# A change to a kernel

A Trainium2 kernel in Tile. Each change is traced through the code before it is run; then its result is given, and at the end why.

## The inputs

From the reference program:

~~~python
D_MODEL = 2048
BATCH = 1
SEQ = 256
DEPTH = 1
EPS = 1e-6
GLA_HEADS = 8
GLA_DV = D_MODEL // 2 // GLA_HEADS
GLA_DK = GLA_DV // 2
GLA_GATE_RANK = 16
GLA_GATE_NORMALIZER = 16.0
GLA_CHUNK = 64
MOBA_HEADS = 8
MOBA_HEAD_DIM = D_MODEL // 2 // MOBA_HEADS
MOBA_BLOCK = 256
MOBA_TOPK = 3
MOBA_QCHUNK = 32
ROPE_THETA = 500000.0
ROPE_DIMS = MOBA_HEAD_DIM // 4
PEER_HEADS = 8
PEER_N_KEYS = 128
PEER_N_EXPERTS = PEER_N_KEYS * PEER_N_KEYS
PEER_QUERY_DIM = 256
PEER_TOPK = 16
PEER_TOKEN_CHUNK = 128
IN_SPLITS = (GLA_HEADS * GLA_DK, GLA_HEADS * GLA_DK, GLA_HEADS * GLA_DV, GLA_HEADS * GLA_DV, GLA_GATE_RANK,
             MOBA_HEADS * MOBA_HEAD_DIM, MOBA_HEADS * MOBA_HEAD_DIM, MOBA_HEADS * MOBA_HEAD_DIM)
IN_WIDTH = sum(IN_SPLITS)
MIX_WIDTH = GLA_HEADS * GLA_DV + MOBA_HEADS * MOBA_HEAD_DIM
kernel_name = "hybrid_gla_moba_peer_adaln"
_drawn_inputs = setup_inputs
def setup_inputs(seed: int = 0) -> dict:
    key = jax.random.key(seed)
    ks = jax.random.split(key, 16)
    D = D_MODEL
    nrm = lambda k, shape, s: jax.random.normal(k, shape, jnp.float32) * s
    return {
        "x": nrm(ks[0], (BATCH, SEQ, D), 1.0),
        "c": nrm(ks[1], (BATCH, D), 1.0),
        "positions": jnp.broadcast_to(jnp.arange(SEQ, dtype=jnp.int32)[None, :], (BATCH, SEQ)),
        "w_ada": nrm(ks[2], (D, 6 * D), 0.5 * D ** -0.5),
        "b_ada": nrm(ks[3], (6 * D,), 0.01),
        "norm1_g": 1.0 + nrm(ks[4], (D,), 0.02),
        "w_in": nrm(ks[5], (D, IN_WIDTH), D ** -0.5),
        "gla_w_a2": nrm(ks[6], (GLA_GATE_RANK, GLA_HEADS * GLA_DK), GLA_GATE_RANK ** -0.5),
        "gla_b_a": nrm(ks[7], (GLA_HEADS * GLA_DK,), 0.1),
        "gla_norm_g": 1.0 + nrm(ks[8], (GLA_DV,), 0.02),
        "moba_q_norm_g": 1.0 + nrm(ks[9], (MOBA_HEAD_DIM,), 0.02),
        "moba_k_norm_g": 1.0 + nrm(ks[10], (MOBA_HEAD_DIM,), 0.02),
        "w_out": nrm(ks[11], (MIX_WIDTH, D), MIX_WIDTH ** -0.5),
        "norm2_g": 1.0 + nrm(ks[12], (D,), 0.02),
        "peer_w_q": nrm(ks[13], (D, PEER_HEADS * PEER_QUERY_DIM), D ** -0.5),
        "peer_sub_keys": nrm(ks[14], (PEER_HEADS, 2, PEER_N_KEYS, PEER_QUERY_DIM // 2), (PEER_QUERY_DIM // 2) ** -0.5),
        "peer_u": nrm(jax.random.fold_in(ks[15], 0), (PEER_N_EXPERTS, D), D ** -0.5),
        "peer_v": nrm(jax.random.fold_in(ks[15], 1), (PEER_N_EXPERTS, D), 1.0),
    }
def setup_inputs(seed=0):
    import zlib
    import numpy as np
    out = dict(_drawn_inputs(seed))
    spreads = {}
    factors = {'norm1_g': 3.979,
     'gla_b_a': 3.576,
     'gla_norm_g': 16.518,
     'moba_q_norm_g': 23.573,
     'moba_k_norm_g': 8.0,
     'norm2_g': 8.0}
    for name, (base, spread) in spreads.items():
        noise = np.random.default_rng([zlib.crc32(name.encode()), seed]).standard_normal(out[name].shape)
        drawn = base * np.exp(spread * noise) if base else spread * noise
        out[name] = __import__('jax').numpy.asarray(drawn.astype(out[name].dtype))
    for name, factor in factors.items():
        out[name] = (out[name] * factor).astype(out[name].dtype)
    return out
~~~

## The kernel

This version passes the check below.

~~~python
import math
from contextlib import ExitStack
import numpy as np
import concourse.bass as bass
import concourse.tile as tile
from concourse import mybir
from concourse._compat import with_exitstack
F32 = mybir.dt.float32
F32R = mybir.dt.float32r
F16 = mybir.dt.float16
I32 = mybir.dt.int32
U32 = mybir.dt.uint32
AF = mybir.ActivationFunctionType
OP = mybir.AluOpType
AX = mybir.AxisListType
PSUM = bass.MemoryType.PSUM
D = 2048
T = 256
KB = D // 128
EPS = 1e-6
NJ = 128
GJ = 16
AHEAD = 12
GATE_SCALE = 4096.0
NEG = -3.0e38
MASKED = -1.0e30
def _pieces(value, bits, n):
    out, rest = [], value
    for _ in range(n - 1):
        e = math.floor(math.log2(abs(rest)))
        step = 2.0 ** (e - bits + 1)
        p = math.trunc(rest / step) * step
        out.append(p)
        rest -= p
    out.append(float(np.float32(rest)))
    return out
@with_exitstack
def hybrid_layer(ctx, tc, x, c, pos, w_ada, b_cols, n1g, w_in, w_ga, wa2, ba, gla_g, q_g, k_g,
                 w_out, n2g, w_q, keys, u, v, out, dbg=None):
    nc = tc.nc
    V, S, G, P = nc.vector, nc.scalar, nc.gpsimd, nc.tensor
    consts = ctx.enter_context(tc.tile_pool(name="consts", bufs=1))
    hTp = ctx.enter_context(tc.tile_pool(name="hTp", bufs=6))
    def dump(name, ap):
        if dbg and name in dbg:
            nc.sync.dma_start(out=dbg[name], in_=ap)
    def const(shape, dtype, name):
        return consts.tile(shape, dtype, name=name)
    ccol = const([128, KB], F32, "ccol")
    nc.sync.dma_start(out=ccol, in_=c)
    jp = const([128, 128], F32, "jp")
    G.iota(jp, pattern=[[1, 128]], base=0, channel_multiplier=-1, allow_small_or_imprecise_dtypes=True)
    ident = const([128, 128], F32, "ident")
    V.tensor_scalar(ident, jp, 0.0, None, op0=OP.is_equal)
    ones = const([128, 128], F32, "ones")
    V.memset(ones, 1.0)
    io128 = const([128, 128], F16, "io128")
    G.iota(io128, pattern=[[1, 128]], base=0, channel_multiplier=0, allow_small_or_imprecise_dtypes=True)
    io16 = const([128, 16], F32, "io16")
    G.iota(io16, pattern=[[1, 16]], base=0, channel_multiplier=0, allow_small_or_imprecise_dtypes=True)
    nhalf = const([128, 16], F32, "nhalf")
    V.memset(nhalf, -0.5)
    bcol = const([128, 96], F32, "bcol")
    nc.sync.dma_start(out=bcol, in_=b_cols)
    ncol = const([128, 2, KB], F32, "ncol")
    nc.sync.dma_start(out=ncol[:, 0], in_=n1g)
    nc.sync.dma_start(out=ncol[:, 1], in_=n2g)
    mod = const([128, 96], F32, "mod")
    acol = const([128, 2, KB], F32, "acol")
    posi = const([128, 2], I32, "posi")
    nc.sync.dma_start(out=posi, in_=pos)
    def load(src, pool):
        raw = pool.tile([128, 2048], F32, name="raw")
        nc.sync.dma_start(out=raw, in_=src)
        return raw
    def rstd_of(pool, ss, n, width, tag):
        r = pool.tile([128, n], F32, name=tag, tag=tag)
        G.tensor_scalar(r, ss, 1.0 / width, EPS, op0=OP.mult, op1=OP.add)
        G.tensor_tensor(r, r, nhalf[:, :n], op=OP.pow)
        return r
    def mm3(ps, lh, ll, rh, rl, start, stop):
        P.matmul(ps, lh, rh, start=start, stop=False)
        P.matmul(ps, lh, rl, start=False, stop=False)
        P.matmul(ps, ll, rh, start=False, stop=stop)
    sc = const([128, KB], F32, "sc")
    S.activation(sc, ccol, AF.Exp, scale=-1.0)
    V.tensor_scalar(sc, sc, 1.0, None, op0=OP.add)
    V.reciprocal(sc, sc)
    V.tensor_tensor(sc, sc, ccol, op=OP.mult)
    def ada_chunk(ch, alloc, pool, psum, tag):
        acc = alloc([128, 512], "ada_acc")
        for b in range(4):
            raw = load(w_ada[ch, b], pool)
            for k in range(4):
                kb = 4 * b + k
                w = raw[:, 512 * k:512 * (k + 1)]
                if kb == 0:
                    V.tensor_scalar(acc, w, sc[:, 0:1], None, op0=OP.mult)
                else:
                    V.scalar_tensor_tensor(acc, w, sc[:, kb:kb + 1], acc, op0=OP.mult, op1=OP.add)
        ps = psum.tile([128, 512], F32, name="ada_ps", tag=tag, bufs=1)
        with tc.high_priority():
            for k in range(4):
                P.matmul(ps[:, k:k + 1], acc[:, 128 * k:128 * (k + 1)], ones[:, 0:1], start=True, stop=True)
            V.tensor_tensor(mod[:, 4 * ch:4 * ch + 4], ps[:, 0:4], bcol[:, 4 * ch:4 * ch + 4], op=OP.add)
    def split(raw, hlp, eng):
        parts = []
        for hf in range(2):
            t = hlp.tile([128, 2, 1024], F32R, name="hl")
            r = raw[:, 1024 * hf:1024 * (hf + 1)]
            S.activation(t[:, 0], r, AF.Copy)
            eng.tensor_tensor(t[:, 1], r, t[:, 0].bitcast(F32), op=OP.subtract)
            parts.append(t)
        return parts
    def modulated(q, zT4, which):
        full = w4([128, 4, T], "full")
        for k in range(4):
            kb = 4 * q + k
            V.tensor_scalar(full[:, k], zT4[:, k], acol[:, which, kb:kb + 1],
                            mod[:, 48 * which + kb:48 * which + kb + 1], op0=OP.mult, op1=OP.add)
        t = hTp.tile([128, 2, 4, T], F32R, name="hT")
        S.activation(t[:, 0], full, AF.Copy)
        V.tensor_tensor(t[:, 1], full, t[:, 0].bitcast(F32), op=OP.subtract)
        return t
    def a_cols(which, q):
        V.scalar_tensor_tensor(acol[:, which, 4 * q:4 * q + 4], mod[:, 48 * which + 16 + 4 * q:48 * which + 20 + 4 * q],
                               1.0, ncol[:, which, 4 * q:4 * q + 4], op0=OP.add, op1=OP.mult)
    front = ExitStack()
    rawp = front.enter_context(tc.tile_pool(name="rawp", bufs=3))
    adap = front.enter_context(tc.tile_pool(name="adap", bufs=2))
    hlp = front.enter_context(tc.tile_pool(name="hl1", bufs=4))
    pj = front.enter_context(tc.tile_pool(name="pj", bufs=6))
    wk = front.enter_context(tc.tile_pool(name="wk", bufs=2))
    c1 = front.enter_context(tc.tile_pool(name="c1", bufs=1))
    psA = front.enter_context(tc.tile_pool(name="psA", bufs=2, space=PSUM))
    def w4(shape, name, dtype=F32):
        return wk.tile(shape, dtype, name=name, tag="w4", bufs=3)
    def w2(shape, name, dtype=F32):
        return wk.tile(shape, dtype, name=name, tag="w2", bufs=4)
    def wa(shape, name):
        return wk.tile(shape, F32, name=name, tag="wa", bufs=1)
    def mm_ps(name="mm"):
        return psA.tile([128, 512], F32, name=name, tag="mm", bufs=3)
    def tp_ps(name="tp"):
        return psA.tile([128, 512], F32, name=name, tag="tp", bufs=2)
    def at_ps(name="at"):
        return psA.tile([128, 512], F32, name=name, tag="at", bufs=2)
    def big(name):
        return pj.tile([128, 2048], F32, name=name, tag="pj")
    def early(name):
        return hTp.tile([128, 2048], F32, name=name, tag="hT")
    xs = []
    for tt in range(2):
        xt = early(f"x{tt}")
        S.dma_start(out=xt, in_=x[128 * tt:128 * (tt + 1)])
        xs.append(xt)
    for tt in range(2):
        ss = wk.tile([128, 2], F32, name="ssh")
        for hf in range(2):
            S.activation(w4([128, 1024], "sq"), xs[tt][:, 1024 * hf:1024 * (hf + 1)], AF.Square, accum_out=ss[:, hf:hf + 1])
        V.tensor_tensor(ss[:, 0:1], ss[:, 0:1], ss[:, 1:2], op=OP.add)
        r = rstd_of(wk, ss[:, 0:1], 1, D, "rs")
        S.activation(xs[tt], xs[tt], AF.Copy, scale=r)
    zTt = [early("zTa"), early("zTb")]
    for p2 in range(8):
        ps = tp_ps()
        for k in range(2):
            for tt in range(2):
                kb = 2 * p2 + k
                P.transpose(ps[:, 256 * k + 128 * tt:256 * k + 128 * (tt + 1)], xs[tt][:, 128 * kb:128 * (kb + 1)], ident)
        S.activation(zTt[p2 // 4][:, 512 * (p2 % 4):512 * (p2 % 4 + 1)], ps, AF.Copy)
    def first_h(q):
        ada_chunk(q, wa, adap, psA, "sm")
        ada_chunk(4 + q, wa, adap, psA, "sm")
        a_cols(0, q)
        zT4 = zTt[q // 2][:, 1024 * (q % 2):1024 * (q % 2 + 1)].rearrange("p (k t) -> p k t", k=4)
        return modulated(q, zT4, 0)
    h1 = first_h(0)
    wa2t = c1.tile([32, 512], F32, name="wa2t")
    S.dma_start(out=wa2t[0:16], in_=wa2)
    S.dma_start(out=wa2t[16:17], in_=ba)
    glag = c1.tile([128, 128], F32, name="glag")
    S.dma_start(out=glag, in_=bass.AP(tensor=gla_g.tensor, offset=gla_g.offset, ap=[[0, 128], [1, 128]]))
    qkg = c1.tile([128, 2, 128], F32, name="qkg")
    S.dma_start(out=qkg[:, 0], in_=bass.AP(tensor=q_g.tensor, offset=q_g.offset, ap=[[0, 128], [1, 128]]))
    S.dma_start(out=qkg[:, 1], in_=bass.AP(tensor=k_g.tensor, offset=k_g.offset, ap=[[0, 128], [1, 128]]))
    wga = w2([128, KB * 16], "wga")
    S.dma_start(out=wga, in_=w_ga)
    cmask = c1.tile([128, 128], F32, name="cmask")
    V.tensor_scalar(cmask, jp, 0.0, MASKED, op0=OP.is_gt, op1=OP.mult)
    low = c1.tile([128, 128], F32, name="low")
    V.tensor_scalar(low, jp, 0.0, 0.0625, op0=OP.is_ge, op1=OP.mult)
    V.memset(low[0:64, 64:128], 0.0)
    upp = c1.tile([128, 128], F32, name="upp")
    V.tensor_scalar(upp, jp, 0.0, 0.0625, op0=OP.is_lt, op1=OP.mult)
    V.memset(upp[64:128, 0:64], 0.0)
    allow = c1.tile([128, 128], U32, name="allow")
    V.tensor_scalar(allow, low, 0.0, None, op0=OP.is_gt)
    chunk_of = c1.tile([128, 2], F32, name="chunk_of")
    V.memset(chunk_of, 0.0)
    V.memset(chunk_of[0:64, 0:1], 0.0625)
    V.memset(chunk_of[64:128, 1:2], 0.0625)
    cs = c1.tile([128, 2, 2, 16], F32, name="cs")
    freq = c1.tile([128, 16], F32, name="freq")
    fr = np.power(np.float32(500000.0), -np.arange(16, dtype=np.float32) * np.float32(2.0 / 32))
    for i in range(16):
        G.memset(freq[:, i:i + 1], float(fr[i]))
    posf = c1.tile([128, 2], F32, name="posf")
    V.tensor_copy(posf, posi)
    ang = c1.tile([128, 2, 2, 16], F32, name="ang")
    for tt in range(2):
        G.tensor_scalar(ang[:, tt, 1], freq, posf[:, tt:tt + 1], None, op0=OP.mult)
    kk = c1.tile([128, 2, 2, 16], F32, name="kk")
    magic = 1.5 * 2.0 ** 23
    def reduce_by(a, k, period, bits, n):
        V.tensor_scalar(k, a, 1.0 / period, magic, op0=OP.mult, op1=OP.add)
        V.tensor_scalar(k, k, magic, None, op0=OP.subtract)
        for p in _pieces(period, bits, n):
            V.scalar_tensor_tensor(a, k, -p, a, op0=OP.mult, op1=OP.add)
    reduce_by(ang[:, :, 1], kk[:, :, 1], 2 * math.pi * 4096, 7, 4)
    reduce_by(ang[:, :, 1], kk[:, :, 1], 2 * math.pi, 10, 3)
    V.tensor_scalar(ang[:, :, 0], ang[:, :, 1], math.pi / 2, None, op0=OP.add)
    reduce_by(ang[:, :, 0], kk[:, :, 0], 2 * math.pi, 10, 3)
    V.tensor_scalar(ang, ang, 3.1415925, -3.1415925, op0=OP.min, op1=OP.max)
    S.activation(cs, ang, AF.Sin)
    mq, mk, mv, gqk, gv, gg = [big(n) for n in ("mq", "mk", "mv", "gqk", "gv", "gg")]
    gahl = c1.tile([128, 2, KB * 16], F32R, name="gahl")
    S.activation(gahl[:, 0], wga, AF.Copy)
    V.tensor_tensor(gahl[:, 1], wga, gahl[:, 0].bitcast(F32), op=OP.subtract)
    ga = c1.tile([128, 2, 16], F32, name="ga")
    for q in range(4):
        hn = first_h(q + 1) if q < 3 else None
        for n in range(12):
            parts = split(load(w_in[n, q], rawp), hlp, G)
            pss = [mm_ps(), mm_ps()]
            for k in range(4):
                for tt in range(2):
                    ts, rs = slice(128 * tt, 128 * (tt + 1)), slice(512 * (k % 2), 512 * (k % 2 + 1))
                    mm3(pss[tt], h1[:, 0, k, ts], h1[:, 1, k, ts], parts[k // 2][:, 0, rs], parts[k // 2][:, 1, rs], k == 0, k == 3)
            for tt in range(2):
                o = (mq, mk, mv, gqk, gv, gg)[n // 2][:, 1024 * tt + 512 * (n % 2):1024 * tt + 512 * (n % 2 + 1)]
                if q == 0:
                    S.activation(o, pss[tt], AF.Copy)
                else:
                    V.tensor_tensor(o, o, pss[tt], op=OP.add)
            if n == 7:
                pga = mm_ps("pga")
                for tt in range(2):
                    for k in range(4):
                        ts, rs = slice(128 * tt, 128 * (tt + 1)), slice(16 * (4 * q + k), 16 * (4 * q + k + 1))
                        mm3(pga[:, 16 * tt:16 * (tt + 1)], h1[:, 0, k, ts], h1[:, 1, k, ts], gahl[:, 0, rs], gahl[:, 1, rs],
                            k == 0, k == 3)
                p3 = pga[:, 0:32].rearrange("p (t r) -> p t r", t=2)
                if q == 0:
                    V.tensor_copy(ga, p3)
                else:
                    V.tensor_tensor(ga, ga, p3, op=OP.add)
        h1 = hn
    qT, kT = early("qT"), early("kT")
    for tt in range(2):
        for i, (src, dst) in enumerate(((mq, qT), (mk, kT))):
            s3 = src[:, 1024 * tt:1024 * (tt + 1)].rearrange("p (h d) -> p h d", h=8)
            sq = w4([128, 8, 128], "sq")
            S.activation(sq, s3, AF.Square)
            ss = wk.tile([128, 8], F32, name="ss8")
            V.tensor_reduce(ss, sq, AX.X, OP.add)
            r = rstd_of(wk, ss, 8, 128, "rs8")
            qn = w4([128, 8, 128], "qn")
            V.tensor_tensor(qn, s3, r[:, :, None].to_broadcast([128, 8, 128]), op=OP.mult)
            G.tensor_tensor(qn, qn, qkg[:, i:i + 1, :].to_broadcast([128, 8, 128]), op=OP.mult)
            cos = cs[:, tt, 0:1, :].to_broadcast([128, 8, 16])
            sin = cs[:, tt, 1:2, :].to_broadcast([128, 8, 16])
            rt = w2([128, 4, 8, 16], "rt")
            V.tensor_tensor(rt[:, 0], qn[:, :, 0:16], cos, op=OP.mult)
            V.tensor_tensor(rt[:, 1], qn[:, :, 16:32], sin, op=OP.mult)
            V.tensor_tensor(rt[:, 2], qn[:, :, 16:32], cos, op=OP.mult)
            V.tensor_tensor(rt[:, 3], qn[:, :, 0:16], sin, op=OP.mult)
            V.tensor_tensor(qn[:, :, 0:16], rt[:, 0], rt[:, 1], op=OP.subtract)
            V.tensor_tensor(qn[:, :, 16:32], rt[:, 2], rt[:, 3], op=OP.add)
            d3 = dst.rearrange("p (h t) -> p h t", h=8)
            for h4 in range(2):
                ps = tp_ps()
                for h in range(4):
                    P.transpose(ps[:, 128 * h:128 * (h + 1)], qn[:, 4 * h4 + h], ident)
                S.activation(d3[:, 4 * h4:4 * h4 + 4, 128 * tt:128 * (tt + 1)],
                             ps.rearrange("p (h t) -> p h t", h=4), AF.Copy)
    mixm = [hTp.tile([128, 2, 4, T], F32R, name="mixm", tag="hT") for _ in range(2)]
    scale = 128.0 ** -0.5
    for tt in range(2):
        nk = tt + 1
        for h2 in range(0, 8, 4 // nk):
            nh = 4 // nk
            ps = at_ps()
            for h in range(nh):
                P.matmul(ps[:, 128 * nk * h:128 * nk * (h + 1)], qT[:, 256 * (h2 + h) + 128 * tt:256 * (h2 + h) + 128 * (tt + 1)],
                         kT[:, 256 * (h2 + h):256 * (h2 + h) + 128 * nk], start=True, stop=True)
            sm = w2([128, nh, 128 * nk], "sm")
            ps3 = ps.rearrange("p (h k) -> p h k", h=nh)
            if nk == 2:
                S.activation(sm[:, :, 0:128], ps3[:, :, 0:128], AF.Copy, scale=scale)
            V.scalar_tensor_tensor(sm[:, :, 128 * tt:], ps3[:, :, 128 * tt:], scale,
                                   cmask[:, None, :].to_broadcast([128, nh, 128]), op0=OP.mult, op1=OP.add)
            mx = wk.tile([128, nh], F32, name="mx")
            V.tensor_reduce(mx, sm, AX.X, OP.max, negate=True)
            den = wk.tile([128, nh], F32, name="den")
            for h in range(nh):
                S.activation(sm[:, h], sm[:, h], AF.Exp, bias=mx[:, h:h + 1], accum_out=den[:, h:h + 1])
            V.reciprocal(den, den)
            V.tensor_tensor(sm, sm, den[:, :, None].to_broadcast([128, nh, 128 * nk]), op=OP.mult)
            pt = tp_ps()
            for h in range(nh):
                for kt in range(nk):
                    P.transpose(pt[:, 128 * (nk * h + kt):128 * (nk * h + kt + 1)], sm[:, h, 128 * kt:128 * (kt + 1)], ident)
            pT = w2([128, 512], "pT")
            S.activation(pT, pt, AF.Copy)
            po = at_ps()
            for h in range(nh):
                for kt in range(nk):
                    P.matmul(po[:, 128 * h:128 * (h + 1)], mv[:, 1024 * kt + 128 * (h2 + h):1024 * kt + 128 * (h2 + h + 1)],
                             pT[:, 128 * (nk * h + kt):128 * (nk * h + kt + 1)], start=kt == 0, stop=kt == nk - 1)
            mt = mixm[h2 // 4]
            po3 = po[:, 0:128 * nh].rearrange("p (h t) -> p h t", h=nh)
            hs, ts = slice(h2 % 4, h2 % 4 + nh), slice(128 * tt, 128 * (tt + 1))
            S.activation(mt[:, 0, hs, ts], po3, AF.Copy)
            V.tensor_tensor(mt[:, 1, hs, ts], po3, mt[:, 0, hs, ts].bitcast(F32), op=OP.subtract)
    gaT = c1.tile([32, T], F32, name="gaT")
    V.memset(gaT, 1.0)
    pgT = tp_ps("pgT")
    for tt in range(2):
        P.transpose(pgT[0:16, 128 * tt:128 * (tt + 1)], ga[:, tt], ident)
    V.tensor_copy(gaT[0:16], pgT[0:16, 0:T])
    mixg = [hTp.tile([128, 2, 4, T], F32R, name="mixg", tag="hT") for _ in range(2)]
    state = w2([128, 512], "state")
    G.memset(state, 0.0)
    for tt in range(2):
        ge, gT = big("ge"), big("gT")
        la, qd, kd, ku = (ge[:, 512 * i:512 * (i + 1)] for i in range(4))
        qdT, kdT = gT[:, 0:512], gT[:, 512:1024]
        pz = at_ps("pz")
        P.matmul(pz, gaT[0:17, 128 * tt:128 * (tt + 1)], wa2t[0:17], start=True, stop=True)
        S.activation(ku, pz, AF.Abs)
        S.activation(ku, ku, AF.Exp, scale=-1.0)
        S.activation(ku, ku, AF.Ln, bias=1.0)
        V.scalar_tensor_tensor(la, pz, 0.0, ku, op0=OP.min, op1=OP.subtract)
        pb = at_ps("pb")
        P.matmul(pb, low, la, start=True, stop=True)
        S.activation(qd, pb, AF.Exp)
        S.activation(kd, pb, AF.Exp, scale=-1.0)
        pu = at_ps("pu")
        P.matmul(pu, upp, la, start=True, stop=True)
        S.activation(ku, pu, AF.Exp)
        pd = at_ps("pd")
        for hp in range(4):
            P.matmul(pd[:, 2 * hp:2 * hp + 2], la[:, 128 * hp:128 * (hp + 1)], chunk_of, start=True, stop=True)
        dec = wk.tile([128, 8], F32, name="dec")
        S.activation(dec, pd[:, 0:8], AF.Exp)
        gq_, gk_ = gqk[:, 1024 * tt:1024 * tt + 512], gqk[:, 1024 * tt + 512:1024 * (tt + 1)]
        V.scalar_tensor_tensor(qd, gq_, 0.125, qd, op0=OP.mult, op1=OP.mult)
        V.tensor_tensor(kd, gk_, kd, op=OP.mult)
        V.tensor_tensor(ku, gk_, ku, op=OP.mult)
        for src, dst in ((qd, qdT), (kd, kdT)):
            ps = tp_ps()
            for hp in range(4):
                P.transpose(ps[:, 128 * hp:128 * (hp + 1)], src[:, 128 * hp:128 * (hp + 1)], ident)
            V.tensor_copy(dst, ps)
        po = []
        for par in range(2):
            pa = at_ps("pa")
            rows = slice(64 * par, 64 * par + 64)
            for h in range(4):
                cols = slice(128 * h, 128 * (h + 1))
                P.matmul(pa[:, cols], kdT[rows, cols], qdT[rows, cols], start=True, stop=True)
            am = gT[:, 1024 + 512 * par:1024 + 512 * (par + 1)]
            G.memset(am, 0.0)
            V.copy_predicated(am.rearrange("p (h l) -> p h l", h=4), allow[:, None, :].to_broadcast([128, 4, 128]), pa.rearrange("p (h l) -> p h l", h=4))
        oo = w4([128, 8, 128], "oo")
        pos_ = [mm_ps("po0"), mm_ps("po1")]
        vt = gv[:, 1024 * tt:1024 * (tt + 1)]
        before = []
        for cc in range(2):
            trow = slice(64 * cc, 64 * (cc + 1))
            before.append(state)
            if tt == 1 and cc == 1:
                break
            pup = at_ps("pup")
            for hh in range(8):
                rows = slice(64 * (hh % 2), 64 * (hh % 2) + 64)
                P.matmul(pup[rows, 128 * (hh // 2):128 * (hh // 2 + 1)], ku[trow, 64 * hh:64 * (hh + 1)],
                         vt[trow, 128 * hh:128 * (hh + 1)], start=True, stop=True)
            new = w2([128, 512], "state")
            for hp in range(4):
                hs = slice(128 * hp, 128 * (hp + 1))
                V.scalar_tensor_tensor(new[:, hs], state[:, hs], dec[:, 2 * hp + cc:2 * hp + cc + 1], pup[:, hs],
                                       op0=OP.mult, op1=OP.add)
            state = new
        for hh in range(8):
            par, slot = hh % 2, hh // 2
            rows, ocol = slice(64 * par, 64 * par + 64), slice(128 * slot, 128 * (slot + 1))
            for cc in range(2):
                P.matmul(pos_[par][64 * cc:64 * (cc + 1), ocol], qdT[rows, 128 * slot + 64 * cc:128 * slot + 64 * (cc + 1)],
                         before[cc][rows, ocol], start=True, stop=False)
            am = gT[:, 1024 + 512 * par + 128 * slot:1024 + 512 * par + 128 * (slot + 1)]
            P.matmul(pos_[par][:, ocol], am, vt[:, 128 * hh:128 * (hh + 1)], start=False, stop=True)
        sg = w4([128, 8, 128], "sg")
        g3 = gg[:, 1024 * tt:1024 * (tt + 1)].rearrange("p (h d) -> p h d", h=8)
        S.activation(sg, g3, AF.Exp, scale=-1.0)
        V.tensor_scalar(sg, sg, 1.0, None, op0=OP.add)
        V.reciprocal(sg, sg)
        G.tensor_tensor(sg, sg, g3, op=OP.mult)
        sq = w4([128, 8, 128], "sq")
        for par in range(2):
            o3 = pos_[par].rearrange("p (h d) -> p h d", h=4)
            S.activation(oo.rearrange("p (h b) d -> p b h d", b=2)[:, par], o3, AF.Copy)
            S.activation(sq.rearrange("p (h b) d -> p b h d", b=2)[:, par], o3, AF.Square)
        ss = wk.tile([128, 8], F32, name="ss8")
        V.tensor_reduce(ss, sq, AX.X, OP.add)
        r = rstd_of(wk, ss, 8, 128, "rs8")
        V.tensor_tensor(oo, oo, r[:, :, None].to_broadcast([128, 8, 128]), op=OP.mult)
        G.tensor_tensor(oo, oo, glag[:, None, :].to_broadcast([128, 8, 128]), op=OP.mult)
        V.tensor_tensor(oo, oo, sg, op=OP.mult)
        for h4 in range(2):
            ps = tp_ps()
            for h in range(4):
                P.transpose(ps[:, 128 * h:128 * (h + 1)], oo[:, 4 * h4 + h], ident)
            p3 = ps.rearrange("p (h t) -> p h t", h=4)
            ts = slice(128 * tt, 128 * (tt + 1))
            S.activation(mixg[h4][:, 0, :, ts], p3, AF.Copy)
            V.tensor_tensor(mixg[h4][:, 1, :, ts], p3, mixg[h4][:, 0, :, ts].bitcast(F32), op=OP.subtract)
    late = [8, 9, 10, 11, 12, 16, 13, 17, 14, 18, 15, 19]
    for ch in late[:4]:
        ada_chunk(ch, wa, adap, psA, "sm")
    gate1 = big("gate1")
    for q in range(4):
        dg = w2([128, 512], "dg")
        for k in range(4):
            V.tensor_scalar(dg[:, 128 * k:128 * (k + 1)], ident, mod[:, 32 + 4 * q + k:33 + 4 * q + k], None, op0=OP.mult)
        ps = tp_ps("g1")
        P.matmul(ps, ones, dg, start=True, stop=True)
        S.activation(gate1[:, 512 * q:512 * (q + 1)], ps, AF.Copy)
    x2 = [hTp.tile([128, 2048], F32, name=f"x2{tt}", tag="hT") for tt in range(2)]
    ssx = c1.tile([128, 2, 4], F32, name="ssx")
    def out_project(half, mix):
        for n in range(4):
            ns = slice(512 * n, 512 * (n + 1))
            pss = [mm_ps(), mm_ps()]
            if half == 0:
                xr = []
                for tt in range(2):
                    xc = w2([128, 512], "xr")
                    nc.sync.dma_start(out=xc, in_=x[128 * tt:128 * (tt + 1), ns])
                    xr.append(xc)
            for b in range(2):
                parts = split(load(w_out[half, n, b], rawp), hlp, G)
                for hf in range(2):
                    for k in range(2):
                        kb = 4 * b + 2 * hf + k
                        for tt in range(2):
                            ts, rs = slice(128 * tt, 128 * (tt + 1)), slice(512 * k, 512 * (k + 1))
                            mm3(pss[tt], mix[kb // 4][:, 0, kb % 4, ts], mix[kb // 4][:, 1, kb % 4, ts],
                                parts[hf][:, 0, rs], parts[hf][:, 1, rs], kb == 0, kb == 7)
            for tt in range(2):
                t = x2[tt][:, ns]
                if half == 0:
                    V.tensor_tensor(t, pss[tt], gate1[:, ns], op=OP.mult)
                    G.tensor_tensor(t, t, xr[tt], op=OP.add)
                else:
                    m = w2([128, 512], "mixed")
                    V.tensor_tensor(m, pss[tt], gate1[:, ns], op=OP.mult)
                    V.tensor_tensor(t, t, m, op=OP.add)
                    S.activation(m, t, AF.Square, accum_out=ssx[:, tt, n:n + 1])
    out_project(0, mixm)
    out_project(1, mixg)
    if dbg:
        for i, m in enumerate(mixg + mixm):
            dump(f"mix{i}", m.bitcast(F32))
    for ch in late[4:]:
        ada_chunk(ch, wa, adap, psA, "sm")
    dump("mod", mod[:, 0:80])
    ktile = big("keys")
    S.dma_start(out=ktile, in_=keys)
    zs = []
    for tt in range(2):
        ss = wk.tile([128, 1], F32, name="ss")
        V.tensor_reduce(ss, ssx[:, tt], AX.X, OP.add)
        r = rstd_of(wk, ss, 1, D, "rs")
        z = big("z2")
        S.activation(z, x2[tt], AF.Copy, scale=r)
        zs.append(z)
    h2 = []
    for q in range(4):
        a_cols(1, q)
        pss = []
        zT4 = w4([128, 4, T], "zT4")
        for k2 in range(2):
            ps = tp_ps()
            for k in range(2):
                for tt in range(2):
                    kb = 4 * q + 2 * k2 + k
                    P.transpose(ps[:, 256 * k + 128 * tt:256 * k + 128 * (tt + 1)], zs[tt][:, 128 * kb:128 * (kb + 1)], ident)
            S.activation(zT4[:, 2 * k2:2 * k2 + 2], ps.rearrange("p (k t) -> p k t", k=2), AF.Copy)
        h2.append(modulated(q, zT4, 1))
    if dbg:
        for tt in range(2):
            dump(f"x2_{tt}", x2[tt])
        for q in range(4):
            dump(f"h2_{q}", h2[q].bitcast(F32))
    idx = const([128, 2, T], F16, "idx")
    ghl = const([128, T, 2], F16, "ghl")
    selt = big("sel")
    sel = selt[:, 0:768].rearrange("p (a b c) -> p a b c", a=2, b=3)
    tv = [selt[:, 1024 + 128 * tt:1152 + 128 * tt].rearrange("p (h k) -> p h k", h=8) for tt in range(2)]
    for h in range(8):
        qt = w2([128, 2, T], "qt")
        for cc in range(2):
            u_ = 2 * h + cc
            parts = split(load(w_q[u_], rawp), hlp, G)
            pq = mm_ps("pq")
            for kb in range(KB):
                pt_ = parts[kb // 8]
                cs_ = slice(128 * (kb % 8), 128 * (kb % 8 + 1))
                hq = h2[kb // 4]
                mm3(pq[:, 0:T], pt_[:, 0, cs_], pt_[:, 1, cs_], hq[:, 0, kb % 4], hq[:, 1, kb % 4], kb == 0, kb == KB - 1)
            S.activation(qt[:, cc], pq[:, 0:T], AF.Copy)
        for tt in range(2):
            ps = at_ps("sps")
            for cc in range(2):
                P.matmul(ps[:, 128 * cc:128 * (cc + 1)], qt[:, cc, 128 * tt:128 * (tt + 1)],
                         ktile[:, 128 * (2 * h + cc):128 * (2 * h + cc + 1)], start=True, stop=True)
            tk = w4([128, 4, 256], "tk")
            sv = tk[:, 0].rearrange("p (c k) -> p c k", c=2)
            sr = tk[:, 1].rearrange("p (c k) -> p c k", c=2)
            cf, cr = tk[:, 2], tk[:, 3]
            cand = cf.rearrange("p (a b) -> p a b", a=16)
            S.activation(sv, ps[:, 0:256].rearrange("p (c k) -> p c k", c=2), AF.Copy)
            if dbg:
                dump(f"s{h}_{tt}", sv)
            val = wk.tile([128, 2, 16], F32, name="val")
            ind = wk.tile([128, 2, 16], U32, name="ind")
            for cc in range(2):
                V.max(val[:, cc, 0:8], sv[:, cc])
                V.max_index(ind[:, cc, 0:8], val[:, cc, 0:8], sv[:, cc])
                V.match_replace(sr[:, cc], val[:, cc, 0:8], sv[:, cc], NEG)
                V.max(val[:, cc, 8:16], sr[:, cc])
                V.max_index(ind[:, cc, 8:16], val[:, cc, 8:16], sr[:, cc])
            indf = wk.tile([128, 2, 16], F32, name="indf")
            V.tensor_copy(indf, ind)
            V.tensor_tensor(cand, val[:, 0, :, None].to_broadcast([128, 16, 16]),
                            val[:, 1:2, :].to_broadcast([128, 16, 16]), op=OP.add)
            ipos = wk.tile([128, 16], U32, name="ipos")
            tvh = tv[tt][:, h]
            V.max(tvh[:, 0:8], cf)
            V.max_index(ipos[:, 0:8], tvh[:, 0:8], cf)
            V.match_replace(cr, tvh[:, 0:8], cf, NEG)
            V.max(tvh[:, 8:16], cr)
            V.max_index(ipos[:, 8:16], tvh[:, 8:16], cr)
            ab = wk.tile([128, 2, 16], U32, name="ab")
            V.tensor_scalar(ab[:, 0], ipos, 4, None, op0=OP.logical_shift_right)
            V.tensor_scalar(ab[:, 1], ipos, 15, None, op0=OP.bitwise_and)
            abf = wk.tile([128, 2, 16], F32, name="abf")
            V.tensor_copy(abf, ab)
            for cc in range(2):
                eq = w2([128, 16, 16], "eq")
                V.tensor_tensor(eq, abf[:, cc, :, None].to_broadcast([128, 16, 16]),
                                io16[:, None, :].to_broadcast([128, 16, 16]), op=OP.is_equal)
                G.tensor_tensor(eq, eq, indf[:, cc:cc + 1, :].to_broadcast([128, 16, 16]), op=OP.mult)
                V.tensor_reduce(sel[:, tt, cc, 16 * h:16 * (h + 1)], eq, AX.X, OP.add)
    for tt in range(2):
        ex = wk.tile([128, 8, 16], F32, name="ex")
        V.tensor_tensor(ex, tv[tt], tv[tt][:, :, 0:1].to_broadcast([128, 8, 16]), op=OP.subtract)
        S.activation(ex, ex, AF.Exp)
        den = wk.tile([128, 8], F32, name="ss8")
        V.tensor_reduce(den, ex, AX.X, OP.add)
        V.reciprocal(den, den)
        V.tensor_tensor(sel[:, tt, 2].rearrange("p (h k) -> p h k", h=8), ex,
                        den[:, :, None].to_broadcast([128, 8, 16]), op=OP.mult)
        ps = tp_ps("selT")
        for i in range(3):
            P.transpose(ps[:, 128 * i:128 * (i + 1)], sel[:, tt, i], ident)
        ts = slice(128 * tt, 128 * (tt + 1))
        V.tensor_copy(idx[:, :, ts], ps[:, 0:256].rearrange("p (c t) -> p c t", c=2))
        V.tensor_scalar(ghl[:, ts, 0], ps[:, 256:384], GATE_SCALE, None, op0=OP.mult)
        V.scalar_tensor_tensor(ghl[:, ts, 1], ps[:, 256:384], GATE_SCALE, ghl[:, ts, 0], op0=OP.mult, op1=OP.subtract)
        if dbg:
            dump(f"sel{tt}", sel[:, tt])
    front.close()
    raw2 = ctx.enter_context(tc.tile_pool(name="raw2", bufs=4, reuse_waits="tile"))
    hl2 = ctx.enter_context(tc.tile_pool(name="hl2", bufs=6, reuse_waits="tile"))
    gp = ctx.enter_context(tc.tile_pool(name="gp", bufs=2, reuse_waits="tile"))
    gelp = ctx.enter_context(tc.tile_pool(name="gelp", bufs=AHEAD, reuse_waits="tile"))
    dk = ctx.enter_context(tc.tile_pool(name="dk", bufs=2, reuse_waits="tile"))
    psU = ctx.enter_context(tc.tile_pool(name="psU", bufs=1, space=PSUM, reuse_waits="tile"))
    def u_block(j):
        parts = split(load(u[j], raw2), hl2, G)
        pa = psU.tile([128, 512], F32, name="pa", tag="A")
        for kb in range(KB):
            pt_ = parts[kb // 8]
            cs_ = slice(128 * (kb % 8), 128 * (kb % 8 + 1))
            hq = h2[kb // 4]
            mm3(pa[:, 0:T], pt_[:, 0, cs_], pt_[:, 1, cs_], hq[:, 0, kb % 4], hq[:, 1, kb % 4], kb == 0, kb == KB - 1)
        g = gelp.tile([128, T], F32, name="gel")
        S.activation(g, pa[:, 0:T], AF.Gelu)
        return g
    def g_chunk(gt, grp, ch):
        t0 = 16 * ch
        pg = psU.tile([128, 16, 2, GJ], F32, name="pg", tag="rot")
        eqj = dk.tile([128, 16, GJ], F16, name="eqj")
        V.tensor_tensor(eqj, io128[:, None, GJ * grp:GJ * (grp + 1)].to_broadcast([128, 16, GJ]),
                        idx[:, 1, t0:t0 + 16, None].to_broadcast([128, 16, GJ]), op=OP.is_equal)
        p2 = dk.tile([128, 16, 2, GJ], F16, name="p2")
        V.tensor_tensor(p2, eqj[:, :, None, :].to_broadcast([128, 16, 2, GJ]),
                        ghl[:, t0:t0 + 16, :, None].to_broadcast([128, 16, 2, GJ]), op=OP.mult)
        for t8 in range(2):
            p1 = dk.tile([128, 8, 128], F16, name="p1")
            V.tensor_tensor(p1, io128[:, None, :].to_broadcast([128, 8, 128]),
                            idx[:, 0, t0 + 8 * t8:t0 + 8 * (t8 + 1), None].to_broadcast([128, 8, 128]), op=OP.is_equal)
            for t in range(8):
                tl = 8 * t8 + t
                P.matmul(pg[:, tl].rearrange("p s j -> p (s j)"), p1[:, t], p2[:, tl].rearrange("p s j -> p (s j)"),
                         start=True, stop=True)
        V.tensor_reduce(gt[:, :, t0:t0 + 16], pg.rearrange("p t s j -> p j t s"), AX.X, OP.add)
    gate2_todo = [20, 21, 22, 23]
    gel, gts = {}, {}
    for j in range(min(AHEAD - 1, NJ)):
        gel[j] = u_block(j)
    gts[0] = gp.tile([128, GJ, T], F32, name="G")
    for ch in range(16):
        g_chunk(gts[0], 0, ch)
    pout, acc = {}, {}
    own = [(0, 0), (1, 0), (1, 1), (2, 0), (3, 0), (3, 1)]
    for o in own:
        pout[o] = psU.tile([128, 512], F32, name="out%d%d" % o, tag="out%d%d" % o)
    order = [(0, 1), (0, 0), (1, 0), (2, 1), (1, 1), (2, 0), (3, 0), (3, 1)]
    for o in order:
        if o not in pout:
            acc[o] = dk.tile([128, 512], F32, name="acc%d%d" % o, bufs=1)
    for j in range(NJ):
        if j + AHEAD - 1 < NJ:
            gel[j + AHEAD - 1] = u_block(j + AHEAD - 1)
        parts = split(load(v[j], raw2), hl2, V)
        grp = j // GJ
        wf = dk.tile([128, T], F32, name="wf")
        V.scalar_tensor_tensor(wf, gel.pop(j), 1.0 / GATE_SCALE, gts[grp][:, j % GJ], op0=OP.mult, op1=OP.mult)
        wt = dk.tile([128, 2, T], F32R, name="wt")
        S.activation(wt[:, 0], wf, AF.Copy)
        V.tensor_tensor(wt[:, 1], wf, wt[:, 0].bitcast(F32), op=OP.subtract)
        for n, tt in order:
            if (n, tt) in pout:
                ps, st, sp = pout[n, tt], j == 0, j == NJ - 1
            else:
                ps, st, sp = psU.tile([128, 512], F32, name="rot", tag="rot"), True, True
            pt_ = parts[n // 2]
            rs, ts = slice(512 * (n % 2), 512 * (n % 2 + 1)), slice(128 * tt, 128 * (tt + 1))
            mm3(ps, wt[:, 0, ts], wt[:, 1, ts], pt_[:, 0, rs], pt_[:, 1, rs], st, sp)
            if (n, tt) in acc:
                if j == 0:
                    V.tensor_copy(acc[n, tt], ps)
                else:
                    V.tensor_tensor(acc[n, tt], acc[n, tt], ps, op=OP.add)
        if grp + 1 < NJ // GJ:
            if j % GJ == 0:
                gts[grp + 1] = gp.tile([128, GJ, T], F32, name="G")
            g_chunk(gts[grp + 1], grp + 1, j % GJ)
        if j % 16 == 8 and gate2_todo:
            ada_chunk(gate2_todo.pop(0), lambda shape, name: dk.tile(shape, F32, name=name, bufs=1), raw2, psU, "rot")
    gate2 = gp.tile([128, 2048], F32, name="gate2", tag="G")
    for q in range(4):
        dg = dk.tile([128, 512], F32, name="ada_acc", bufs=1)
        for k in range(4):
            V.tensor_scalar(dg[:, 128 * k:128 * (k + 1)], ident, mod[:, 80 + 4 * q + k:81 + 4 * q + k], None, op0=OP.mult)
        ps = psU.tile([128, 512], F32, name="g2", tag="rot")
        P.matmul(ps, ones, dg, start=True, stop=True)
        S.activation(gate2[:, 512 * q:512 * (q + 1)], ps, AF.Copy)
    fin = gp.tile([128, 2, 2048], F32, name="fin", tag="G")
    for n, tt in order:
        ns = slice(512 * n, 512 * (n + 1))
        f = fin[:, tt, ns]
        V.tensor_tensor(f, acc[n, tt] if (n, tt) in acc else pout[n, tt], gate2[:, ns], op=OP.mult)
        V.tensor_tensor(f, f, x2[tt][:, ns], op=OP.add)
        nc.sync.dma_start(out=out[128 * tt:128 * (tt + 1), ns], in_=f)
def layout(inputs):
    a = {k: np.asarray(v) for k, v in inputs.items()}
    cc = np.ascontiguousarray
    cols = lambda t: cc(t.reshape(-1, 128).T)
    w_in = a["w_in"]
    main = np.concatenate([w_in[:, 3088:6160], w_in[:, 0:3072]], axis=1)
    return {
        "x": cc(a["x"].reshape(T, D)),
        "c": cc(a["c"].reshape(128, KB)),
        "pos": cc(a["positions"].reshape(2, 128).T),
        "w_ada": cc(a["w_ada"].reshape(128, 4, 4, 24, 512).transpose(3, 1, 0, 2, 4)).reshape(24, 4, 128, 2048),
        "b_cols": cols(a["b_ada"]),
        "n1g": cols(a["norm1_g"]),
        "w_in": cc(main.reshape(4, 4, 128, 12, 512).transpose(3, 0, 2, 1, 4)).reshape(12, 4, 128, 2048),
        "w_ga": cc(w_in[:, 3072:3088].reshape(KB, 128, 16).transpose(1, 0, 2)).reshape(128, KB * 16),
        "wa2": cc(a["gla_w_a2"]),
        "ba": cc(a["gla_b_a"].reshape(1, 512)),
        "gla_g": cc(a["gla_norm_g"].reshape(1, 128)),
        "q_g": cc(a["moba_q_norm_g"].reshape(1, 128)),
        "k_g": cc(a["moba_k_norm_g"].reshape(1, 128)),
        "w_out": cc(a["w_out"].reshape(2, 2, 4, 128, 4, 512)[::-1].transpose(0, 4, 1, 3, 2, 5)).reshape(2, 4, 2, 128, 2048),
        "n2g": cols(a["norm2_g"]),
        "w_q": cc(a["peer_w_q"].reshape(KB, 128, 16, 128).transpose(2, 1, 0, 3)).reshape(16, 128, 2048),
        "keys": cc(a["peer_sub_keys"].reshape(16, 128, 128).transpose(2, 0, 1)).reshape(128, 2048),
        "u": cc(a["peer_u"].reshape(128, 128, KB, 128).transpose(1, 3, 2, 0)).reshape(128, 128, 2048),
        "v": cc(a["peer_v"].reshape(128, 128, D).transpose(1, 0, 2)),
    }
def kernel(**inputs):
    import concourse.bacc as _bacc
    from concourse.bass_utils import run_bass_kernel_spmd as _run
    nc = _bacc.Bacc("TRN2", target_bir_lowering=False, num_devices=1)
    arrays, args = {}, []
    for name, a in layout(inputs).items():
        arrays[f"in_{name}_dram"] = a
        args.append(nc.dram_tensor(f"in_{name}_dram", a.shape, mybir.dt.from_np(a.dtype), kind="ExternalInput").ap())
    args.append(nc.dram_tensor("out_0_dram", (T, D), F32, kind="ExternalOutput").ap())
    with tile.TileContext(nc) as tc:
        hybrid_layer(tc, *args)
    r = _run(nc, [arrays], core_ids=[0])
    return r.results[0]["out_0_dram"].reshape(1, T, D)
~~~

## The check

Each version is built for the chip and then run in the instruction-level simulator with its race detector on. The run must end, and the outputs must be finite and agree with the reference within bounds. A version can fail by a data race, a semaphore race, a deadlock, NaN or inf, wrong values, a read of memory that it has not written, or a refusal by the build. The simulator fills memory that was never written with NaN and refuses most reads of bytes that still belong to an earlier tile. Tile gives a tile its slot at its first write; tiles of one tag take their slots in the order in which the code first writes them, while other ready work may be reordered; a deadlock over slots is found when the kernel is built. The race detector takes semaphore waits and drains, with what follows from them, as order. Queue order serves between TensorE's matmuls and transposes, except in the row-tile case below; on another engine it does not order a compute instruction's write after an earlier compute instruction's read, whatever the distance. It also counts as data races, when nothing orders them, two engines on one PSUM bank and 32-partition quadrant, reads included; two matmuls from different row tiles of one tiling mode into one bank and quadrant; and two Pool instructions in which different Q7 cores both read or both write the same 16 partitions, the cores being counted from each operand's start partition. A wait on an engine's compute instruction covers its earlier compute instructions. Most reads of SBUF or PSUM bytes last written under another tensor's name are refused, padding included.

## Change 1, to the kernel above

~~~diff
--- before.py
+++ after.py
@@ -228,15 +228,14 @@
     S.activation(gahl[:, 0], wga, AF.Copy)
     V.tensor_tensor(gahl[:, 1], wga, gahl[:, 0].bitcast(F32), op=OP.subtract)
     ga = c1.tile([128, 2, 16], F32, name="ga")
-    for q in range(4):
-        hn = first_h(q + 1) if q < 3 else None
-        for n in range(12):
+    def project(q, h, ns):
+        for n in ns:
             parts = split(load(w_in[n, q], rawp), hlp, G)
             pss = [mm_ps(), mm_ps()]
             for k in range(4):
                 for tt in range(2):
                     ts, rs = slice(128 * tt, 128 * (tt + 1)), slice(512 * (k % 2), 512 * (k % 2 + 1))
-                    mm3(pss[tt], h1[:, 0, k, ts], h1[:, 1, k, ts], parts[k // 2][:, 0, rs], parts[k // 2][:, 1, rs], k == 0, k == 3)
+                    mm3(pss[tt], h[:, 0, k, ts], h[:, 1, k, ts], parts[k // 2][:, 0, rs], parts[k // 2][:, 1, rs], k == 0, k == 3)
             for tt in range(2):
                 o = (mq, mk, mv, gqk, gv, gg)[n // 2][:, 1024 * tt + 512 * (n % 2):1024 * tt + 512 * (n % 2 + 1)]
                 if q == 0:
@@ -248,14 +247,18 @@
                 for tt in range(2):
                     for k in range(4):
                         ts, rs = slice(128 * tt, 128 * (tt + 1)), slice(16 * (4 * q + k), 16 * (4 * q + k + 1))
-                        mm3(pga[:, 16 * tt:16 * (tt + 1)], h1[:, 0, k, ts], h1[:, 1, k, ts], gahl[:, 0, rs], gahl[:, 1, rs],
+                        mm3(pga[:, 16 * tt:16 * (tt + 1)], h[:, 0, k, ts], h[:, 1, k, ts], gahl[:, 0, rs], gahl[:, 1, rs],
                             k == 0, k == 3)
                 p3 = pga[:, 0:32].rearrange("p (t r) -> p t r", t=2)
                 if q == 0:
                     V.tensor_copy(ga, p3)
                 else:
                     V.tensor_tensor(ga, ga, p3, op=OP.add)
-        h1 = hn
+    h1 = [h1]
+    for q in range(4):
+        if q < 3:
+            h1.append(first_h(q + 1))
+        project(q, h1[q], range(12) if q < 2 else range(6))
     qT, kT = early("qT"), early("kT")
     for tt in range(2):
         for i, (src, dst) in enumerate(((mq, qT), (mk, kT))):
@@ -323,19 +326,23 @@
             hs, ts = slice(h2 % 4, h2 % 4 + nh), slice(128 * tt, 128 * (tt + 1))
             S.activation(mt[:, 0, hs, ts], po3, AF.Copy)
             V.tensor_tensor(mt[:, 1, hs, ts], po3, mt[:, 0, hs, ts].bitcast(F32), op=OP.subtract)
+    for q in (2, 3):
+        project(q, h1[q], range(6, 12))
     gaT = c1.tile([32, T], F32, name="gaT")
     V.memset(gaT, 1.0)
     pgT = tp_ps("pgT")
     for tt in range(2):
         P.transpose(pgT[0:16, 128 * tt:128 * (tt + 1)], ga[:, tt], ident)
     V.tensor_copy(gaT[0:16], pgT[0:16, 0:T])
-    mixg = [hTp.tile([128, 2, 4, T], F32R, name="mixg", tag="hT") for _ in range(2)]
-    state = w2([128, 512], "state")
-    G.memset(state, 0.0)
-    for tt in range(2):
-        ge, gT = big("ge"), big("gT")
+    ges, decs = [], []
+    gTT = None
+    for tt in range(2):
+        ge = big("ge")
+        if gTT is None:
+            gTT = big("gTT")
+        ges.append(ge)
         la, qd, kd, ku = (ge[:, 512 * i:512 * (i + 1)] for i in range(4))
-        qdT, kdT = gT[:, 0:512], gT[:, 512:1024]
+        qdT, kdT = gTT[:, 1024 * tt:1024 * tt + 512], gTT[:, 1024 * tt + 512:1024 * (tt + 1)]
         pz = at_ps("pz")
         P.matmul(pz, gaT[0:17, 128 * tt:128 * (tt + 1)], wa2t[0:17], start=True, stop=True)
         S.activation(ku, pz, AF.Abs)
@@ -353,6 +360,7 @@
         for hp in range(4):
             P.matmul(pd[:, 2 * hp:2 * hp + 2], la[:, 128 * hp:128 * (hp + 1)], chunk_of, start=True, stop=True)
         dec = wk.tile([128, 8], F32, name="dec")
+        decs.append(dec)
         S.activation(dec, pd[:, 0:8], AF.Exp)
         gq_, gk_ = gqk[:, 1024 * tt:1024 * tt + 512], gqk[:, 1024 * tt + 512:1024 * (tt + 1)]
         V.scalar_tensor_tensor(qd, gq_, 0.125, qd, op0=OP.mult, op1=OP.mult)
@@ -363,53 +371,51 @@
             for hp in range(4):
                 P.transpose(ps[:, 128 * hp:128 * (hp + 1)], src[:, 128 * hp:128 * (hp + 1)], ident)
             V.tensor_copy(dst, ps)
-        po = []
         for par in range(2):
             pa = at_ps("pa")
             rows = slice(64 * par, 64 * par + 64)
             for h in range(4):
                 cols = slice(128 * h, 128 * (h + 1))
                 P.matmul(pa[:, cols], kdT[rows, cols], qdT[rows, cols], start=True, stop=True)
-            am = gT[:, 1024 + 512 * par:1024 + 512 * (par + 1)]
+            am = ge[:, 512 * par:512 * (par + 1)]
             G.memset(am, 0.0)
-            V.copy_predicated(am.rearrange("p (h l) -> p h l", h=4), allow[:, None, :].to_broadcast([128, 4, 128]), pa.rearrange("p (h l) -> p h l", h=4))
-        oo = w4([128, 8, 128], "oo")
-        pos_ = [mm_ps("po0"), mm_ps("po1")]
-        vt = gv[:, 1024 * tt:1024 * (tt + 1)]
-        before = []
-        for cc in range(2):
-            trow = slice(64 * cc, 64 * (cc + 1))
-            before.append(state)
-            if tt == 1 and cc == 1:
-                break
-            pup = at_ps("pup")
-            for hh in range(8):
-                rows = slice(64 * (hh % 2), 64 * (hh % 2) + 64)
-                P.matmul(pup[rows, 128 * (hh // 2):128 * (hh // 2 + 1)], ku[trow, 64 * hh:64 * (hh + 1)],
-                         vt[trow, 128 * hh:128 * (hh + 1)], start=True, stop=True)
-            new = w2([128, 512], "state")
-            for hp in range(4):
-                hs = slice(128 * hp, 128 * (hp + 1))
-                V.scalar_tensor_tensor(new[:, hs], state[:, hs], dec[:, 2 * hp + cc:2 * hp + cc + 1], pup[:, hs],
-                                       op0=OP.mult, op1=OP.add)
-            state = new
+            V.copy_predicated(am.rearrange("p (h l) -> p h l", h=4), allow[:, None, :].to_broadcast([128, 4, 128]),
+                              pa.rearrange("p (h l) -> p h l", h=4))
+    states = [w4([128, 2, 512], "states") for _ in range(2)]
+    before = [states[0][:, 0], states[0][:, 1], states[1][:, 0], states[1][:, 1]]
+    G.memset(before[0], 0.0)
+    for cc in range(3):
+        tt, trow = cc // 2, slice(64 * (cc % 2), 64 * (cc % 2 + 1))
+        ku = ges[tt][:, 1536:2048]
+        pup = at_ps("pup")
+        for hh in range(8):
+            rows = slice(64 * (hh % 2), 64 * (hh % 2) + 64)
+            P.matmul(pup[rows, 128 * (hh // 2):128 * (hh // 2 + 1)], ku[trow, 64 * hh:64 * (hh + 1)],
+                     gv[trow, 1024 * tt + 128 * hh:1024 * tt + 128 * (hh + 1)], start=True, stop=True)
+        for hp in range(4):
+            hs, dc = slice(128 * hp, 128 * (hp + 1)), 2 * hp + cc % 2
+            V.scalar_tensor_tensor(before[cc + 1][:, hs], before[cc][:, hs], decs[tt][:, dc:dc + 1], pup[:, hs],
+                                   op0=OP.mult, op1=OP.add)
+    mixg = [hTp.tile([128, 2, 4, T], F32R, name="mixg", tag="hT") for _ in range(2)]
+    for tt in range(2):
+        qdT = gTT[:, 1024 * tt:1024 * tt + 512]
+        po_ = [at_ps("po0"), at_ps("po1")]
         for hh in range(8):
             par, slot = hh % 2, hh // 2
             rows, ocol = slice(64 * par, 64 * par + 64), slice(128 * slot, 128 * (slot + 1))
             for cc in range(2):
-                P.matmul(pos_[par][64 * cc:64 * (cc + 1), ocol], qdT[rows, 128 * slot + 64 * cc:128 * slot + 64 * (cc + 1)],
-                         before[cc][rows, ocol], start=True, stop=False)
-            am = gT[:, 1024 + 512 * par + 128 * slot:1024 + 512 * par + 128 * (slot + 1)]
-            P.matmul(pos_[par][:, ocol], am, vt[:, 128 * hh:128 * (hh + 1)], start=False, stop=True)
-        sg = w4([128, 8, 128], "sg")
+                P.matmul(po_[par][64 * cc:64 * (cc + 1), ocol], qdT[rows, 128 * slot + 64 * cc:128 * slot + 64 * (cc + 1)],
+                         before[2 * tt + cc][rows, ocol], start=True, stop=False)
+            P.matmul(po_[par][:, ocol], ges[tt][:, 512 * par + 128 * slot:512 * par + 128 * (slot + 1)],
+                     gv[:, 1024 * tt + 128 * hh:1024 * tt + 128 * (hh + 1)], start=False, stop=True)
+        sg, oo, sq = w4([128, 8, 128], "sg"), w4([128, 8, 128], "oo"), w4([128, 8, 128], "sq")
         g3 = gg[:, 1024 * tt:1024 * (tt + 1)].rearrange("p (h d) -> p h d", h=8)
         S.activation(sg, g3, AF.Exp, scale=-1.0)
         V.tensor_scalar(sg, sg, 1.0, None, op0=OP.add)
         V.reciprocal(sg, sg)
         G.tensor_tensor(sg, sg, g3, op=OP.mult)
-        sq = w4([128, 8, 128], "sq")
         for par in range(2):
-            o3 = pos_[par].rearrange("p (h d) -> p h d", h=4)
+            o3 = po_[par].rearrange("p (h d) -> p h d", h=4)
             S.activation(oo.rearrange("p (h b) d -> p b h d", b=2)[:, par], o3, AF.Copy)
             S.activation(sq.rearrange("p (h b) d -> p b h d", b=2)[:, par], o3, AF.Square)
         ss = wk.tile([128, 8], F32, name="ss8")
~~~

### Trace

1. The diff, hunk by hunk.
 - Hunk 1: the projection loop becomes `project(q, h, ns)`. Tags: `raw`, `hl`, `mm` (3 banks).
 - Hunk 2: `h1` becomes a list. q 0 and 1 run n 0..11, q 2 and 3 run n 0..5. `hT` tiles (6 slots) live longer.
 - Hunk 3: n 6..11 for q 2 and 3 move after the MoBA block. The `state` tiles under `w2` go. `gT` for each tt becomes one `gTT` under `pj` (6 slots), and `mixg` moves later.
 - Hunk 4: `decs` keeps both `dec` tiles.
 - Hunk 5: `am` moves to `ge[:, 0:1024]`. The states become two `w4` tiles (3 slots). Outputs move from `mm` to `at` (2 banks). `sg`, `oo` and `sq` are taken together from `w4`.

2. Are the projection sums still complete? For `gqk`, n = 6 with q = 0 writes by `S.activation(o, pss[tt], AF.Copy)`, then q = 1 adds. After MoBA, `for q in (2, 3)` adds the other two. For `mq`, n = 0 runs with q 0, 1, 2, 3 before `qT`. `ga` is copied at q = 0, n = 7 and added at q = 1, 2, 3; its transpose comes after the second loop. Every total has four terms before its first reader.

3. Do six `hT` slots suffice? The first writes are x0, x1, zTa, zTb, hT0, hT1, hT2, hT3, qT, kT, mixm0, mixm1, mixg0, mixg1. hT2 and hT3 take the slots of x0 and x1, whose transposes need nothing later. At qT and kT, zTa and zTb are free, since `first_h(3)` precedes `project(2, ...)`, and so are hT0 and hT1, last read by q 0 and 1. These four slots serve qT, kT and the two mixm. Live then: hT2, hT3, qT, kT, mixm0, mixm1, exactly six. mixg is first written after MoBA and the late projection, when four of those are finished. Then mixm, mixg and two x2 make six, and the four h2 tiles replace mixm and mixg. This tag closes.

4. Do six `pj` slots suffice? mq, mk, mv, gqk, gv and gg fill them. ge0 is written at `S.activation(ku, pz, AF.Abs)` and can take mq, finished with `qT`. gTT is first written at `V.tensor_copy(dst, ps)` in tt = 0 and takes mk. ge1 takes mv, last read by the MoBA matmuls. Live: gqk, gv, gg, ge0, gTT, ge1, six again. `gate1` comes after gqk's last reader. No cycle here.

5. Does `am` in `ge` destroy something still needed? Columns 0..511 are `la`, read by the pb, pu and pd matmuls; 512..1023 are `qd`, read by its transposes. Both precede the memset in code, and the overlap is inside one tile, so Tile orders those accesses. `kd` (1024..1535) and `ku` (1536..2047) are untouched, and the later `ges[tt][:, 1536:2048]` is indeed `ku`. The memset covers all of `am` before `copy_predicated`.

6. Is the state recurrence right? cc = 0: tt 0, rows 0..63, column `2*hp`, before[0] to before[1]. cc = 1: tt 0, rows 64..127, column `2*hp + 1`, to before[2]. cc = 2: tt 1, rows 0..63, column `2*hp`, to before[3]. The outputs read `before[2 * tt + cc]`: 0, 1, then 2, 3. The memset covers `before[0]`; each later half is written in four 128-column parts. `dec` has two slots for two live tiles. Values agree with the old chain.

7. Row tiles in one bank: inside one `pup`, `trow` is fixed, so all matmuls share the row tile. Inside `po_[par]`, the 64-row operands all sit at `64*par`, and the third matmul spans 128 rows. The grouping per bank remains as it was: one 64-row position per bank. No two different row tiles of the 64-row mode meet there.

8. Do three `w4` slots hold what is live? Each tile is 1024 fp32 per partition. First-write order from the states on: states[0] (memset), states[1] (cc = 1 update), then for tt = 0 sg, oo, sq. Call the slots A, B, C. states[0] gets A, states[1] gets B, sg gets C. Earlier `w4` users finish without needing these.
 - states[0] is last read by the tt = 0 matmuls with before[0] and before[1]; the update to before[2] is also done by then. A becomes free and oo takes it.
 - sq needs a third slot. C holds sg until `V.tensor_tensor(oo, oo, sg, op=OP.mult)`. That follows the multiplication by `r`, which follows `V.tensor_reduce(ss, sq, AX.X, OP.add)`, so C waits on sq itself.
 - A holds oo until the transposes, later still.
 - B holds states[1], read by `before[2 * tt + cc]` at tt = 1, that is before[2] and before[3]. It is free only after the tt = 1 output matmuls.

9. Can the tt = 1 output matmuls run ahead, as ready work may be reordered? Their targets are `at_ps("po0"), at_ps("po1")` of tt = 1, tag `at`, `bufs=2`. The preceding two tiles of that tag are po0 and po1 of tt = 0, holding both banks. Each is released only after `S.activation(sq.rearrange(...)[:, par], o3, AF.Square)`, which writes sq. So:
 - sq (tt 0) waits for B;
 - B waits for the tt = 1 matmuls reading before[2] and before[3];
 - those wait for an `at` bank;
 - both banks wait for the Squares into sq (tt 0).
 The circle is closed.

10. Can another allocation order break it? Tiles of one tag are first written in code order, so sq cannot precede states[1] or sg, and the tt = 1 po tiles cannot precede those of tt = 0. oo and sq are distinct tiles with no shared storage. Handing A to oo or any other free slot leaves the count at four live tiles (states[1], sg, oo, sq) over three slots. In the old code the states were in `w2` and outputs in `mm`; the `w4` users at this point were only oo, sg and sq, exactly three. The removed placement is what had kept that count at three.

11. Remaining places. The `mm` tag now serves only projections there, two or three banks with prompt copies. `at` in the pa and pup phase uses tiles one after another, each released by a Vector read. Pool sizes do not grow: states are the `w4` maximum, and no slot count changes. No data race or unwritten read appeared.

12. Weighing: the wait circle of steps 8 to 10 is independent of timing and arises while slots are assigned, so it should be met at build, before any value is computed. Nothing else competes. The forecast is a deadlock over the `w4` and `at` slots at the first `sq` of the GLA output loop.

Verdict before the run: it deadlocks (chance of passing: 3 in 100).

### Result

The version deadlocked.

~~~text
DeadlockException: Deadlock detected!
Tile xr_3096 (needed by I-3097, InstDMACopy from kernel.py::456) is waiting for a slot of tag 'w2' of pool 'wk' (bufs=4); all of that tag's slots are held by dg_3059, dg_3067, dg_3075, dg_3083.
Tile mm_3169 (needed by I-3185, InstMatmult from kernel.py::82) is waiting for a slot of tag 'mm' (without tag= or offset=, a tile's tag is its name) of pool 'psA' (bufs=3); all of that tag's slots are held by mm_3094, mm_3095, mm_3168.
Tile hl_3250 (needed by I-3251, InstActivation from kernel.py::111) is waiting for a slot of tag 'hl' (without tag= or offset=, a tile's tag is its name) of pool 'hl1' (bufs=4); all of that tag's slots are held by hl_3176, hl_3179, hl_3208, hl_3211.
Tile raw_3354 (needed by I-3355, InstDMACopy from kernel.py::74) is waiting for a slot of tag 'raw' (without tag= or offset=, a tile's tag is its name) of pool 'rawp' (bufs=3); all of that tag's slots are held by raw_3248, raw_3280, raw_3322.
Tile po0_2875 (needed by I-2877, InstMatmult from kernel.py::407) is waiting for a slot of tag 'at' of pool 'psA' (bufs=2); all of that tag's slots are held by po0_2816, po1_2817.
Tile sq_2844 (needed by I-2850, InstActivation from kernel.py::420) is waiting for a slot of tag 'w4' of pool 'wk' (bufs=3); all of that tag's slots are held by oo_2843, sg_2842, states_2773.
If the tiles on a line above must be live at the same time, raise bufs= for their tag or give some of them another tag.
  line 722, in kernel: with tile.TileContext(nc) as tc:
~~~

## Trying a fix

Steps 8 to 10 found this: `sq_2844` waits on `w4`, held by `oo_2843`, `sg_2842` and `states_2773`, while `po0_2875` waits on `at`, held by `po0_2816` and `po1_2817`. The states can go outside `w4`; `pj` has room once `gqk` is finished.

~~~diff
--- before.py
+++ after.py
@@ -382,6 +382,6 @@
             V.copy_predicated(am.rearrange("p (h l) -> p h l", h=4), allow[:, None, :].to_broadcast([128, 4, 128]),
                               pa.rearrange("p (h l) -> p h l", h=4))
-    states = [w4([128, 2, 512], "states") for _ in range(2)]
-    before = [states[0][:, 0], states[0][:, 1], states[1][:, 0], states[1][:, 1]]
+    states = big("states")
+    before = [states[:, 512 * i:512 * (i + 1)] for i in range(4)]
     G.memset(before[0], 0.0)
     for cc in range(3):
~~~

`w4` again holds only `sg`, `oo` and `sq`, so the Squares free both `at` banks without waiting for the tt = 1 outputs. The new `pj` tile is first written after `ge1` and takes a slot once `gqk` has had its last reader: `gv`, `gg`, two `ge`, `gTT` and `states` make six. `gate1` then waits for a GLA tile, on which nothing in GLA depends. The remaining risk is a value fault or race that the deadlock hid. Chance of passing: 88 in 100.

The patched version passed the check.

The run confirms that the deadlock is gone and, in the simulator, that values and order hold; the patched version was not run on a chip. The patch cures the fault. It adds waits: `G.memset(before[0], 0.0)` waits for the last read of `gqk` in tt = 1, and `gate1` for a later slot. The four dead 512-column regions, `kd` in each `ge` and `kdT` in `gTT`, could hold the states too; no run tested that.

## Why change 1 failed

The rule that decides the case is that a tile waiting for a slot of a full tag deadlocks when the last reader of each tile holding that tag's slots waits, directly or through a slot of another tag, for an instruction that needs the waiting tile. It comes from the message and the stated slot rules. Before the change the states lay in `w2` and the outputs in `mm`, so `w4` had only `oo`, `sg` and `sq` to hold here.

On a chip. The build stops while the instructions are being ordered, so no program exists and nothing reaches a chip.

The trace in hindsight. Steps 8 to 10 decided it, and the message prints the same holders' lists for `sq` and `po0`. The message names no `hT` or `pj` wait, which agrees with the counts of six in steps 3 and 4. The patched version keeps those placements and adds one `pj` tile after `gqk` is finished. Steps 5 to 7, on values and row tiles, could not be tested by the failing version, which was never run; the patched version keeps the recurrence and the `po_` matmuls and passed the check.

To carry over. When long-lived tiles such as recurrence states move into a tag shared with temporaries, count the tiles live in each loop trip against `bufs`. Then test whether the last reader of the long-lived tile itself waits, directly or for a slot, here of the `at` tag, on an instruction that needs the starved tile, here the Squares that write `sq`.
